# A change to a kernel

A Trainium2 kernel in Tile for eight cores. Each change is traced through the code before it is run; then its result is given, and at the end why.

## The inputs

From the reference program:

~~~python
D_MODEL = 1024
BATCH = 1
SEQ = 256
DEPTH = 2
CHUNK = 64
Q_BLOCK = 128
MLA_HEADS = 8
MLA_Q_LORA = 384
MLA_KV_LORA = 256
MLA_NOPE_DIM = 64
MLA_ROPE_DIM = 32
MLA_V_DIM = 64
ROPE_THETA = 10000.0
SWA_Q_HEADS = 8
SWA_KV_HEADS = 2
SWA_HEAD_DIM = 64
SWA_WINDOW = 128
SWA_WINDOW_CHUNKS = SWA_WINDOW // CHUNK
DENSE_FF = 2816
N_EXPERTS = 8
TOP_K = 2
EXPERT_FF = 3584
N_DENSE = (DEPTH + 1) // 2
N_MOE = DEPTH // 2
N_BRANCHES = 2
RMS_EPS = 1e-6
NEG_INF = -1e30
IN_SIZES = (
    MLA_Q_LORA,
    MLA_KV_LORA,
    MLA_ROPE_DIM,
    SWA_Q_HEADS * SWA_HEAD_DIM,
    SWA_KV_HEADS * SWA_HEAD_DIM,
    SWA_KV_HEADS * SWA_HEAD_DIM,
    N_BRANCHES * D_MODEL,
)
IN_COLS = sum(IN_SIZES)
IN_OFFSETS = [int(v) for v in np.cumsum(IN_SIZES)[:-1]]
kernel_name = "hybrid_mla_swa_sink_moe_streaming"
_drawn_inputs = setup_float32
def setup_float32(seed: int = 0) -> dict:
    key = jax.random.key(0)
    ks = jax.random.split(key, 32)
    f32 = jnp.float32
    def nrm(k, shape, fan_in):
        return jax.random.normal(k, shape, f32) * (fan_in ** -0.5)
    def gain(k, shape):
        return 1.0 + 0.1 * jax.random.normal(k, shape, f32)
    return {
        "x": jax.random.normal(ks[0], (BATCH, SEQ, D_MODEL), f32),
        "g_attn_norm": gain(ks[1], (DEPTH, D_MODEL)),
        "w_in": nrm(ks[2], (DEPTH, D_MODEL, IN_COLS), D_MODEL),
        "b_gate": 0.1 * jax.random.normal(ks[3], (DEPTH, N_BRANCHES * D_MODEL), f32),
        "g_q_norm": gain(ks[4], (DEPTH, MLA_Q_LORA)),
        "w_q_up": nrm(ks[5], (DEPTH, MLA_Q_LORA, MLA_HEADS * (MLA_NOPE_DIM + MLA_ROPE_DIM)), MLA_Q_LORA),
        "g_kv_norm": gain(ks[6], (DEPTH, MLA_KV_LORA)),
        "w_kv_up": nrm(ks[7], (DEPTH, MLA_KV_LORA, MLA_HEADS * (MLA_NOPE_DIM + MLA_V_DIM)), MLA_KV_LORA),
        "sinks": jax.random.normal(ks[8], (DEPTH, SWA_Q_HEADS), f32),
        "w_br_mla": nrm(ks[9], (DEPTH, MLA_HEADS * MLA_V_DIM, D_MODEL), MLA_HEADS * MLA_V_DIM),
        "w_br_swa": nrm(ks[10], (DEPTH, SWA_Q_HEADS * SWA_HEAD_DIM, D_MODEL), SWA_Q_HEADS * SWA_HEAD_DIM),
        "w_out": nrm(ks[11], (DEPTH, D_MODEL, D_MODEL), D_MODEL),
        "g_ffn_norm": gain(ks[12], (DEPTH, D_MODEL)),
        "dense_w_gate": nrm(ks[13], (N_DENSE, D_MODEL, DENSE_FF), D_MODEL),
        "dense_w_up": nrm(ks[14], (N_DENSE, D_MODEL, DENSE_FF), D_MODEL),
        "dense_w_down": nrm(ks[15], (N_DENSE, DENSE_FF, D_MODEL), DENSE_FF),
        "w_router": nrm(ks[16], (N_MOE, D_MODEL, N_EXPERTS), D_MODEL),
        "moe_w_gate": nrm(ks[17], (N_MOE, N_EXPERTS, D_MODEL, EXPERT_FF), D_MODEL),
        "moe_w_up": nrm(ks[18], (N_MOE, N_EXPERTS, D_MODEL, EXPERT_FF), D_MODEL),
        "moe_w_down": nrm(ks[19], (N_MOE, N_EXPERTS, EXPERT_FF, D_MODEL), EXPERT_FF),
        "g_final": gain(ks[20], (D_MODEL,)),
    }
def setup_float32(seed=0):
    import zlib
    import numpy as np
    out = dict(_drawn_inputs(seed))
    spreads = {}
    factors = {'g_q_norm': 3.485, 'sinks': 2.873}
    for name, (base, spread) in spreads.items():
        noise = np.random.default_rng([zlib.crc32(name.encode()), seed]).standard_normal(out[name].shape)
        drawn = base * np.exp(spread * noise) if base else spread * noise
        out[name] = __import__('jax').numpy.asarray(drawn.astype(out[name].dtype))
    for name, factor in factors.items():
        out[name] = (out[name] * factor).astype(out[name].dtype)
    return out
def setup_inputs():
    return {k: jnp.asarray(v).astype(jnp.bfloat16) for k, v in setup_float32(0).items()}
~~~

## The kernel

This version passes the check below.

~~~python
import numpy as np
import ml_dtypes
from contextlib import ExitStack
import concourse.bass as bass
from concourse import mybir
F32 = mybir.dt.float32
BF = mybir.dt.bfloat16
U32 = mybir.dt.uint32
I32 = mybir.dt.int32
ALU = mybir.AluOpType
ACTF = mybir.ActivationFunctionType
AX = mybir.AxisListType
GR = [list(range(8))]
MESH = ("core_a", "core_b", "hbm")
EPS = 1e-6
C = 96
D = 1024
LN_EXP, SILU = 6, 18
RELEASE = (7, 3, 4, 6, 11, 6, 3, 8, 3, 4, 4, 99)
def input_shard_spec():
    return {
        "w_q_up": (None, None, MESH),
        "w_kv_up": (None, None, MESH),
        "g_q_norm": (None, MESH),
        "g_kv_norm": (None, MESH),
        "w_br_mla": (None, None, MESH),
        "w_br_swa": (None, None, MESH),
        "w_out": (None, None, MESH),
        "g_ffn_norm": (None, MESH),
        "sinks": (None, MESH),
        "w_router": (None, MESH, None),
        "dense_w_gate": (None, None, MESH),
        "dense_w_up": (None, None, MESH),
        "dense_w_down": (None, MESH, None),
        "moe_w_gate": (None, MESH, None, None),
        "moe_w_up": (None, MESH, None, None),
        "moe_w_down": (None, MESH, None, None),
    }
def _consts():
    p = np.arange(128)
    cb = np.zeros((128, 864), np.float32)
    cb[:, 0:128] = np.eye(128)
    cb[:, 128:256] = (p[:, None] <= p[None, :])
    for j in range(32):
        cb[96 + (j + 16) % 32, 256 + j] = 1.0
    for i in range(2):
        for t in range(16):
            cb[t::16, 288 + 32 * i + 16 * i + t] = 1.0
    ch = p // 64
    diag = np.where(ch[None, :] <= ch[:, None], 0.0, -1e30)
    cb[:, 352:480] = diag
    cb[:, 608:736] = diag
    cb[:, 736:864] = p[None, :] + 1
    cf = np.zeros((64, 512), np.float32)
    inv = 1.0 / (10000.0 ** (np.arange(0, 32, 2, dtype=np.float32) / 32))
    ang = np.arange(256, dtype=np.float32)[:, None] * inv[None, :]
    cos = np.concatenate([np.cos(ang).T, np.cos(ang).T], 0)
    sin = np.concatenate([-np.sin(ang).T, np.sin(ang).T], 0)
    cf[0:32, 0:256] = cos
    cf[32:64, 0:256] = sin
    cf[32:64, 256:512] = 2 * cos
    cf[0:32, 256:512] = 2 * sin
    pc = np.zeros((8, 128, 385), np.float32)
    for h in range(8):
        slope = np.float32(2.0 ** (-8.0 * (h + 1.0) / 8))
        for b, (qb, kb) in enumerate(((0, 0), (1, 0), (1, 1))):
            q = qb * 128 + p[:, None]
            k = kb * 128 + p[None, :]
            ok = (k // 64 <= q // 64) & (k // 64 >= q // 64 - 1)
            pc[h, :, b * 128:(b + 1) * 128] = np.where(ok, -slope * np.abs(q - k), -1e30)
        pc[h, :, 384] = h
    return cb.astype(ml_dtypes.bfloat16), cf, pc
def kernel(tc, ins, outs):
    nc = tc.nc
    out = outs[0]
    V, S, T, G = nc.vector, nc.scalar, nc.tensor, nc.gpsimd
    cb_np, cf_np, pc_np = _consts()
    cb_d = nc.inline_tensor(cb_np, name="constb")
    cf_d = nc.inline_tensor(cf_np, name="constf")
    pc_d = nc.inline_tensor(pc_np, name="constp")
    def table(n):
        S.add_instruction(mybir.InstLoadActFuncSet(act_func_set_id=n, name=nc.get_next_instruction_name(), ins=[], outs=[]))
    es = ExitStack()
    cpool = es.enter_context(tc.sbuf_pool(name="cpool", bufs=1))
    wpool = es.enter_context(tc.sbuf_pool(name="wpool", bufs=1))
    mpool = es.enter_context(tc.sbuf_pool(name="mpool", bufs=5))
    apool = es.enter_context(tc.sbuf_pool(name="apool", bufs=1))
    psum = es.enter_context(tc.psum_pool(name="psum", bufs=7))
    wpsum = es.enter_context(tc.psum_pool(name="wpsum", bufs=1))
    es.enter_context(tc.manual_schedule(engines={mybir.EngineType.PE, mybir.EngineType.Activation, mybir.EngineType.DVE, mybir.EngineType.SP}))
    def bank(name, dt=F32):
        return psum.tile([128, 512 if dt == F32 else 1024], dt, name=name, tag="bank")
    NB = {32: 24, 64: 6, 256: 7, 512: 10, 1024: 11, 2048: 3, 4096: 7}
    def act(shape, dt, name):
        n = int(np.prod(shape[1:])) * (2 if dt == BF else 4)
        c = next(x for x in sorted(NB) if n <= x)
        return apool.tile(shape, dt, name=name, tag=f"t{c}", bufs=NB[c])
    xtok = act([128, 2, D], BF, "xtok")
    nc.sync.dma_start(out=xtok[:, 0, :], in_=ins["x"][0, 0:128])
    nc.scalar.dma_start(out=xtok[:, 1, :], in_=ins["x"][0, 128:256])
    pid = nc.sync.partition_id()
    gpid = nc.gpsimd.partition_id()
    cb = cpool.tile([128, 864], BF, name="cb")
    nc.scalar.dma_start(out=cb[:], in_=cb_d[:, :])
    ident, upper, perm, sel = cb[:, 0:128], cb[:, 128:256], cb[:, 256:288], cb[:, 288:352]
    mlamask, iot = cb[:, 352:736], cb[:, 736:864]
    grow = cpool.tile([16, 128], BF, name="grow")
    nc.scalar.dma_start(out=grow[:], in_=ins["g_attn_norm"][:, :].rearrange("l (k p) -> (l k) p", p=128))
    glat = cpool.tile([128, 2], BF, name="glat")
    G.dma_start(out=glat[0:48, :], in_=ins["g_q_norm"][:, :].rearrange("l p -> p l"))
    G.dma_start(out=glat[64:96, :], in_=ins["g_kv_norm"][:, :].rearrange("l p -> p l"))
    pc = cpool.tile([128, 385], F32, name="pc")
    ecol = pc[:, 384:385]
    cf = cpool.tile([128, 512], F32, name="cf")
    qrope, krope = cf[:, 0:256], cf[:, 256:512]
    bg = cpool.tile([128, 2, 2], BF, name="bg")
    gff = cpool.tile([128, 2], BF, name="gff")
    snk = cpool.tile([128, 2], BF, name="snk")
    gfin = cpool.tile([32, D], BF, name="gfin")
    wr = cpool.tile([128, 8], BF, name="wr")
    G.dma_start(out=snk[:], in_=ins["sinks"][:, :].rearrange("l o -> (l o)").partition_broadcast(128))
    G.dma_start(out=gff[:], in_=ins["g_ffn_norm"][:, :].rearrange("l p -> p l"))
    table(LN_EXP)
    epsc = cpool.tile([128, 5], F32, name="epsc")
    for i_, N_ in enumerate((D, 384, 256)):
        V.memset(epsc[:, i_:i_ + 1], N_ * EPS)
    V.memset(epsc[:, 3:4], float(np.log(16.0)))
    V.memset(epsc[:, 4:5], float(np.log(32.0)))
    ones = cpool.tile([128, 128], BF, name="ones")
    V.memset(ones[:], 1.0)
    wsrc = cpool.tile([128, 256], BF, name="wsrc")
    V.memset(wsrc[:], 0.5)
    wps = wpsum.tile([128, 512], F32, name="wps")
    def warm(n):
        for _ in range(n):
            T.matmul(wps[:, 0:256], lhsT=wsrc[:, 0:128], rhs=wsrc[:], start=True, stop=True, skip_group_check=True)
    glf = cpool.tile([128, 2], F32, name="glf")
    V.memset(glf[:], 1.0)
    tokn = cpool.tile([1, 32], F32, name="tokn")
    W = []
    pending = []
    def wload(dst, src):
        pending.append((dst, src))
    def pump(n, after=None):
        for _ in range(min(n, len(pending))):
            dst, src = pending.pop(0)
            one = nc.sync.dma_start(out=dst, in_=src)
            if after is not None:
                tc.add_manual_dep(one.ins, after.ins.name, mybir.DependencyInfo(mybir.DependencyClass.Sync, mybir.DependencyReason.DATA), reason="behind the exchange")
    def load_attn(l):
        w = {}
        wi = ins["w_in"]
        w["L"] = wpool.tile([128, 8, 128], BF, name=f"wL{l}", tag="wL")
        w["QK"] = wpool.tile([128, 8, 128], BF, name=f"wQK{l}", tag="wQK")
        w["V"] = wpool.tile([128, 8, 64], BF, name=f"wV{l}", tag="wV")
        w["GT"] = wpool.tile([128, 8, 2, 128], BF, name=f"wGT{l}", tag="wGT")
        w["Q"] = wpool.tile([48, 8, 128], BF, name=f"wQ{l}", tag="wQ")
        w["KV"] = wpool.tile([96, 8, 128], BF, name=f"wKV{l}", tag="wKV")
        w["BM"] = wpool.tile([64, 8, 128], BF, name=f"wBM{l}", tag="wBM")
        w["BS"] = wpool.tile([64, 8, 128], BF, name=f"wBS{l}", tag="wBS")
        w["O"] = wpool.tile([128, 8, 128], BF, name=f"wO{l}", tag="wO")
        def cols(dst, off, n):
            wload(dst, wi[l, :, bass.ds(off, n)].rearrange("(k p) n -> p k n", p=128))
        if l == 0:
            V.memset(w["L"][:, :, 48:64], 0.0)
        cols(w["L"][:, :, 0:48], pid * 48, 48)
        cols(w["L"][:, :, 64:96], pid * 32 + 384, 32)
        cols(w["L"][:, :, 96:128], 640, 32)
        kvh = (pid // 4) * 64
        cols(w["QK"][:, :, 0:64], pid * 64 + 672, 64)
        cols(w["QK"][:, :, 64:128], kvh + 1184, 64)
        cols(w["V"][:], kvh + 1312, 64)
        if l == 0:
            wload(pc[:], pc_d[bass.ds(pid, 1)].rearrange("o p n -> (o p) n"))
            wload(cf[64:128], cf_d[:, :])
        wload(w["Q"][:, :, 0:96], ins["w_q_up"][l].rearrange("(r p) n -> p r n", p=48))
        wload(w["KV"][64:96], ins["w_kv_up"][l].rearrange("(r p) n -> p r n", p=32))
        cols(w["GT"][:, :, 1, :], pid * 128 + 2464, 128)
        cols(w["GT"][:, :, 0, :], pid * 128 + 1440, 128)
        wload(w["BS"][:], ins["w_br_swa"][l].rearrange("(r p) n -> p r n", p=64))
        wload(w["BM"][:], ins["w_br_mla"][l].rearrange("(r p) n -> p r n", p=64))
        wload(w["O"][:], ins["w_out"][l].rearrange("(k p) n -> p k n", p=128))
        W.append(w)
    load_attn(0)
    wdg = mpool.tile([128, 8, 352], BF, name="wdg", tag="mg")
    wdu = mpool.tile([128, 8, 352], BF, name="wdu", tag="mu")
    wdd = mpool.tile([128, 3, D], BF, name="wdd", tag="md")
    for h in range(2):
        wload(wdg[:, 4 * h:4 * h + 4, :], ins["dense_w_gate"][0, 512 * h:512 * h + 512].rearrange("(k p) n -> p k n", p=128))
        wload(wdu[:, 4 * h:4 * h + 4, :], ins["dense_w_up"][0, 512 * h:512 * h + 512].rearrange("(k p) n -> p k n", p=128))
    wload(wdd[:, 0:2, :], ins["dense_w_down"][0, 0:256].rearrange("(k p) n -> p k n", p=128))
    wload(wdd[0:96, 2, :], ins["dense_w_down"][0, 256:352])
    load_attn(1)
    MG, MU, MD = [], [], []
    for j in range(7):
        g = mpool.tile([128, 8, 512], BF, name="mg", tag="mg")
        u = mpool.tile([128, 8, 512], BF, name="mu", tag="mu")
        d = mpool.tile([128, 4, D], BF, name="md", tag="md")
        for h in range(4):
            wload(g[:, 2 * h:2 * h + 2, :], ins["moe_w_gate"][0, 0, 256 * h:256 * h + 256, 512 * j:512 * j + 512].rearrange("(k p) n -> p k n", p=128))
            wload(u[:, 2 * h:2 * h + 2, :], ins["moe_w_up"][0, 0, 256 * h:256 * h + 256, 512 * j:512 * j + 512].rearrange("(k p) n -> p k n", p=128))
        for h in range(4):
            wload(d[:, h, :], ins["moe_w_down"][0, 0, 512 * j + 128 * h:512 * j + 128 * h + 128, :])
        MG.append(g)
        MU.append(u)
        MD.append(d)
    pump(10)
    xs = act([128, 2, 128], BF, "xs")
    G.dma_start(out=bg[:, 0, :], in_=ins["b_gate"][0].rearrange("(b n) -> n b", b=2)[bass.ds(gpid * 128, 128), :])
    G.dma_start(out=bg[:, 1, :], in_=ins["b_gate"][1].rearrange("(b n) -> n b", b=2)[bass.ds(gpid * 128, 128), :])
    nstream = [0]
    nrel = [0]
    def bcast(dst, src, pattern, kind="repeat", mark=None):
        nstream[0] += 1
        n = nstream[0]
        with tc.collective(replica_groups=GR, shared_outs=[dst], sems=1, stream=f"s{n}") as cc:
            (r,) = cc.sems
            inc = cc.remote_dma_broadcast_einops(dst, src, remote_sem=r, **{kind: pattern})
            if mark is not None:
                one = G.tensor_copy(tokn[:, n:n + 1], mark)
                pump(RELEASE[nrel[0]], one)
                nrel[0] += 1
            cc.wait_inc(r, inc, acquire=[dst])
    warm(20)
    ssx = act([128, 2], F32, "ssx")
    rx = act([128, 2], F32, "rx")
    xn = act([128, 2, D], BF, "xn")
    gat = cpool.tile([128, 16], F32, name="gat")
    pgr = bank("pgr", BF)
    pt = [bank("pt", BF) for _ in range(2)]
    jnk = act([128, D], BF, "jnk")
    jnk2 = act([128, D], BF, "jnk")
    S.activation(jnk[:], xtok[:, 0, :], ACTF.Square, accum_out=ssx[:, 0:1])
    V.tensor_tensor_reduce(jnk2[:], xtok[:, 1, :], xtok[:, 1, :], 1.0, 0.0, ALU.mult, ALU.add, ssx[:, 1:2])
    for i in range(2):
        lnx = act([128, 1], F32, "lnx")
        S.activation(lnx[:], ssx[:, i:i + 1], ACTF.Ln, bias=epsc[:, 0:1])
        S.activation(rx[:, i:i + 1], lnx[:], ACTF.Exp, scale=-0.5)
        V.tensor_scalar(xn[:, i, :], xtok[:, i, :], rx[:, i:i + 1], 32.0, op0=ALU.mult, op1=ALU.mult)
    T.transpose(pgr[:, 0:16], grow[:], ident[0:16, 0:16])
    V.tensor_copy(gat[:], pgr[:, 0:16])
    V.tensor_copy(glf[0:48, :], glat[0:48, :])
    V.tensor_copy(glf[64:96, :], glat[64:96, :])
    warm(5)
    XT = act([128, 8, 256], BF, "XT")
    for i in range(2):
        for k in range(8):
            T.transpose(pt[k // 4][:, 256 * (k % 4) + 128 * i:256 * (k % 4) + 128 * i + 128], xn[:, i, 128 * k:128 * k + 128], ident)
    for k in range(8):
        src = pt[k // 4][:, 256 * (k % 4):256 * (k % 4) + 256]
        if k < 4:
            S.activation(XT[:, k, :], src, ACTF.Copy, scale=gat[:, k:k + 1])
        else:
            V.tensor_scalar(XT[:, k, :], src, gat[:, k:k + 1], None, op0=ALU.mult)
    def rsq(ps, i, shape, name, lift=None):
        ln = act(shape, F32, name + "ln")
        S.activation(ln[:], ps, ACTF.Ln, bias=epsc[0:shape[0], i:i + 1])
        t = act(shape, F32, name)
        if lift is None:
            S.activation(t[:], ln[:], ACTF.Exp, scale=-0.5)
        else:
            S.activation(t[:], ln[:], ACTF.Exp, scale=-0.5, bias=lift)
        return t
    class Soft:
        def scores(self, ps, rows, bias, scale):
            sc = self.sc = act([128, 384], F32, "sc")
            if rows is None:
                V.scalar_tensor_tensor(sc[:], ps, scale, bias, op0=ALU.mult, op1=ALU.add)
            else:
                V.scalar_tensor_tensor(sc[:, 0:128], ps[:, 0:128], rows[:, 0:1], bias[:, 0:128], op0=ALU.mult, op1=ALU.add)
                V.scalar_tensor_tensor(sc[:, 128:384], ps[:, 128:384], rows[:, 1:2], bias[:, 128:384], op0=ALU.mult, op1=ALU.add)
        def top(self, sink):
            self.sink = sink
            m = act([128, 2], F32, "mx")
            nm = self.nm = act([128, 2], F32, "nm")
            V.tensor_reduce(m[:, 0:1], self.sc[:, 0:128], axis=AX.X, op=ALU.max)
            V.tensor_reduce(m[:, 1:2], self.sc[:, 128:384], axis=AX.X, op=ALU.max)
            if sink is not None:
                V.tensor_scalar(nm[:], m[:], sink, -1.0, op0=ALU.max, op1=ALU.mult)
            else:
                V.tensor_scalar(nm[:], m[:], -1.0, None, op0=ALU.mult)
        def exps(self):
            p = self.p = act([128, 384], BF, "p")
            den = self.den = act([128, 2], F32, "den")
            nm, sc = self.nm, self.sc
            S.activation(p[:, 0:128], sc[:, 0:128], ACTF.Exp, bias=nm[:, 0:1], accum_out=den[:, 0:1])
            S.activation(p[:, 128:384], sc[:, 128:384], ACTF.Exp, bias=nm[:, 1:2], accum_out=den[:, 1:2])
            if self.sink is not None:
                self.es = act([128, 2], F32, "es")
                S.activation(self.es[:], nm[:], ACTF.Exp, bias=self.sink)
        def norm(self):
            if self.sink is not None:
                V.tensor_tensor(self.den[:], self.den[:], self.es[:], ALU.add)
            rec = act([128, 2], F32, "rec")
            V.reciprocal(rec[:], self.den[:])
            pn = self.pn = act([128, 384], BF, "pn")
            V.tensor_scalar(pn[:, 0:128], self.p[:, 0:128], rec[:, 0:1], None, op0=ALU.mult)
            V.tensor_scalar(pn[:, 128:384], self.p[:, 128:384], rec[:, 1:2], None, op0=ALU.mult)
        def turn(self):
            pt = bank("ppt", BF)
            for b in range(3):
                T.transpose(pt[:, 128 * b:128 * b + 128], self.pn[:, 128 * b:128 * b + 128], ident)
            self.pT = act([128, 384], BF, "pT")
            V.tensor_copy(self.pT[:], pt[:, 0:384])
        def values(self, vt):
            po = bank("po")
            T.matmul(po[0:64, 0:256], lhsT=vt[:, 0, :], rhs=self.pT[:, 0:256], start=True, stop=False, skip_group_check=True)
            T.matmul(po[0:64, 128:256], lhsT=vt[:, 1, :], rhs=self.pT[:, 256:384], start=False, stop=True, skip_group_check=True)
            o = act([64, 256], BF, "o")
            S.copy(o[:], po[0:64, 0:256])
            O = act([64, 8, 256], BF, "O")
            bcast(O[:], o[:], "R p f -> S p R f", mark=o[0:1, 0:1])
            return O
    def attn(l, rhs, res):
        w = W[l]
        def proj(wt, name, m=128):
            ps = bank(name)
            for k in range(8):
                T.matmul(ps[0:m, 0:256], lhsT=wt(k), rhs=rhs(k), start=(k == 0), stop=(k == 7))
            return ps
        psL = proj(lambda k: w["L"][:, k, :], "psL")
        L = act([128, 256], BF, "L")
        V.tensor_scalar(L[:], psL[:, 0:256], glf[:, l:l + 1], None, op0=ALU.mult)
        LAT = act([96, 8, 256], BF, "LAT")
        bcast(LAT[:], L[0:96, :], "R p f -> S p R f")
        lsq = act([96, 256], BF, "lsq")
        S.activation(lsq[:], psL[0:96, 0:256], ACTF.Square)
        psQK = proj(lambda k: w["QK"][:, k, :], "psQK")
        ps1 = bank("ps1")
        T.matmul(ps1[0:1, 0:256], lhsT=ones[0:48, 0:1], rhs=lsq[0:48, :], start=True, stop=True)
        T.matmul(ps1[0:1, 256:512], lhsT=ones[64:96, 0:1], rhs=lsq[64:96, :], start=True, stop=True)
        qT = act([64, 256], BF, "qT")
        kT = act([64, 256], BF, "kT")
        S.copy(qT[:], psQK[0:64, 0:256])
        S.copy(kT[:], psQK[64:128, 0:256])
        s2 = act([1, 512], BF, "s2")
        S.copy(s2[:], ps1[0:1, :])
        SS = cpool.tile([8, 512], BF, name=f"SS{l}")
        bcast(SS[:], s2[:], "R p f -> S (R p) f", mark=s2[:, 0:1])
        psP = bank("psP")
        T.matmul(psP[64:96, 0:256], lhsT=perm[96:128, :], rhs=L[96:128, :], start=True, stop=True)
        psV = proj(lambda k: w["V"][:, k, :], "psV", 64)
        psS = bank("psS")
        T.matmul(psS[:, 0:128], lhsT=qT[:, 0:128], rhs=kT[:, 0:128], start=True, stop=True)
        T.matmul(psS[:, 128:384], lhsT=qT[:, 128:256], rhs=kT[:, 0:256], start=True, stop=True)
        vT = act([64, 256], BF, "vT")
        S.copy(vT[:], psV[0:64, 0:256])
        if l == 0:
            dup_rope(0)
        KT = act([96, 256], BF, "KT")
        kr1 = act([96, 256], F32, "kr1")
        kr2 = act([96, 256], F32, "kr2")
        if l == 0:
            V.tensor_copy(snkf[:], snk[:])
            V.tensor_copy(gfff[:], gff[:])
        V.tensor_tensor(kr2[64:96, :], psP[64:96, 0:256], krope[64:96, :], ALU.mult)
        V.tensor_tensor(kr1[64:96, :], L[96:128, :], krope[96:128, :], ALU.mult)
        V.tensor_tensor(KT[64:96, :], kr1[64:96, :], kr2[64:96, :], ALU.add)
        sw = Soft()
        sw.scores(psS[:, 0:384], None, pc[:, 0:384], 0.125)
        sw.top(snkf[:, l:l + 1])
        psQ = bank("psQ")
        for r in range(8):
            T.matmul(psQ[:, 0:256], lhsT=w["Q"][:, r, :], rhs=LAT[0:48, r, :], start=(r == 0), stop=(r == 7))
        pvt = bank("pvt", BF)
        for i in range(2):
            T.transpose(pvt[:, 64 * i:64 * i + 64], vT[:, 128 * i:128 * i + 128], ident[0:64, 0:64])
        vt = act([128, 2, 64], BF, "vt")
        S.copy(vt[:], pvt[:, 0:128].rearrange("p (i d) -> p i d", i=2))
        psK = bank("psK")
        for r in range(8):
            T.matmul(psK[0:64, 0:256], lhsT=w["KV"][64:96, r, 0:64], rhs=LAT[64:96, r, :], start=(r == 0), stop=(r == 7))
        QT = act([96, 256], BF, "QT")
        S.copy(QT[0:64, :], psQ[0:64, 0:256])
        psR = bank("psR")
        T.matmul(psR[0:64, 0:256], lhsT=ones[0:8, 0:64], rhs=SS[:, 256:512], start=True, stop=True)
        for i in range(2):
            for j in range(2):
                T.matmul(psR[:, 256 + 2 * j + i:257 + 2 * j + i], lhsT=SS[:, 256 * j + 128 * i:256 * j + 128 * i + 128], rhs=ones[0:8, 0:1], start=True, stop=True)
        psVm = bank("psVm")
        for i in range(2):
            for r in range(8):
                T.matmul(psVm[:, 64 * i:64 * i + 64], lhsT=LAT[64:96, r, 128 * i:128 * i + 128], rhs=w["KV"][64:96, r, 64:128], start=(r == 0), stop=(r == 7))
        sw.exps()
        rkv = rsq(psR[0:64, 0:256], 2, [64, 256], "rkv")
        rqc = rsq(psR[:, 256:258], 1, [128, 2], "rqc")
        rkc = rsq(psR[:, 258:260], 2, [128, 2], "rkc", lift=epsc[:, 3:4])
        qr1 = act([96, 256], F32, "qr1")
        qr2 = act([96, 256], F32, "qr2")
        V.tensor_tensor(qr1[64:96, :], psQ[64:96, 0:256], qrope[64:96, :], ALU.mult)
        V.tensor_tensor(qr2[64:96, :], psQ[96:128, 0:256], qrope[96:128, :], ALU.mult)
        V.tensor_tensor(QT[64:96, :], qr1[64:96, :], qr2[64:96, :], ALU.add)
        sw.norm()
        V.scalar_tensor_tensor(KT[0:64, :], psK[0:64, 0:256], 32.0, rkv[:], op0=ALU.mult, op1=ALU.mult)
        warm(2)
        sw.turn()
        psS2 = bank("psS2")
        T.matmul(psS2[:, 0:128], lhsT=QT[:, 0:128], rhs=KT[:, 0:128], start=True, stop=True)
        T.matmul(psS2[:, 128:384], lhsT=QT[:, 128:256], rhs=KT[:, 0:256], start=True, stop=True)
        psG1 = proj(lambda k: w["GT"][:, k, 1, :], "psG")
        vm = act([128, 2, 64], BF, "vm")
        for i in range(2):
            S.activation(vm[:, i, :], psVm[:, 64 * i:64 * i + 64], ACTF.Copy, scale=rkc[:, i:i + 1])
        ml = Soft()
        ml.scores(psS2[:, 0:384], rqc, mlamask, None)
        OS = sw.values(vt)
        ml.top(None)
        ml.exps()
        if l == 0:
            V.tensor_copy(bgf[:], bg[:])
        z1 = act([128, 256], F32, "gz")
        V.tensor_scalar(z1[:], psG1[:, 0:256], bgf[:, l, 1:2], -40.0, op0=ALU.add, op1=ALU.max)
        psG0 = proj(lambda k: w["GT"][:, k, 0, :], "psG")
        z0 = act([128, 256], F32, "gz")
        warm(2)
        def sigmoid(z, name):
            e = act([128, 256], F32, "ge")
            S.activation(e[:], z[:], ACTF.Exp, scale=-1.0)
            S.activation(e[:], e[:], ACTF.Ln, bias=1.0)
            g = act([128, 256], F32, name)
            S.activation(g[:], e[:], ACTF.Exp, scale=-1.0)
            return g
        g1 = sigmoid(z1, "g1")
        ml.norm()
        ml.turn()
        V.tensor_scalar(z0[:], psG0[:, 0:256], bgf[:, l, 0:1], -40.0, op0=ALU.add, op1=ALU.max)
        OM = ml.values(vm)
        g0 = sigmoid(z0, "g0")
        xres = res()
        psB = bank("psB")
        for r in range(8):
            T.matmul(psB[:, 0:256], lhsT=w["BS"][:, r, :], rhs=OS[:, r, :], start=(r == 0), stop=(r == 7))
        ms = act([128, 256], F32, "ms")
        V.tensor_tensor(ms[:], g1[:], psB[:, 0:256], ALU.mult)
        warm(7)
        psB2 = bank("psB2")
        for r in range(8):
            T.matmul(psB2[:, 0:256], lhsT=w["BM"][:, r, :], rhs=OM[:, r, :], start=(r == 0), stop=(r == 7))
        mm = act([128, 256], F32, "mm")
        V.tensor_tensor(mm[:], g0[:], psB2[:, 0:256], ALU.mult)
        mg = act([128, 256], BF, "mgd")
        V.tensor_tensor(mg[:], mm[:], ms[:], ALU.add)
        MGt = act([128, 8, 256], BF, "MGt")
        bcast(MGt[:], mg[:], "R p f -> S p R f", mark=mg[0:1, 0:1])
        warm(18)
        psY = bank("psY")
        for r in range(8):
            T.matmul(psY[:, 0:256], lhsT=w["O"][:, r, :], rhs=MGt[:, r, :], start=(r == 0), stop=(r == 7))
        xnew = act([128, 256], F32, "xnew")
        V.tensor_tensor(xnew[:], psY[:, 0:256], xres, ALU.add)
        return xnew
    def dup_rope(l):
        w = W[l]
        S.copy(w["Q"][:, :, 96:112], w["Q"][:, :, 80:96])
        S.copy(w["Q"][:, :, 112:128], w["Q"][:, :, 64:80])
    bgf = cpool.tile([128, 2, 2], F32, name="bgf")
    snkf = cpool.tile([128, 2], F32, name="snkf")
    gfff = cpool.tile([128, 2], F32, name="gfff")
    G.dma_start(out=xs[:], in_=ins["x"][0, :, bass.ds(gpid * 128, 128)].rearrange("(i p) d -> p i d", p=128))
    def first_res():
        pxs = bank("pxs", BF)
        for i in range(2):
            T.transpose(pxs[:, 128 * i:128 * i + 128], xs[:, i, :], ident)
        xres = act([128, 256], F32, "xres")
        S.copy(xres[:], pxs[:, 0:256])
        return xres[:]
    x1 = attn(0, lambda k: XT[:, k, :], first_res)
    xg = act([128, 256], BF, "xg")
    V.tensor_scalar(xg[:], x1[:], gfff[:, 0:1], None, op0=ALU.mult)
    XT1 = act([128, 8, 256], BF, "XT1")
    bcast(XT1[:], xg[:], "R p f -> S p R f")
    sq = act([128, 256], BF, "sq")
    S.activation(sq[:], x1[:], ACTF.Square)
    ps = bank("ps1")
    T.matmul(ps[0:1, 0:256], lhsT=ones[:, 0:1], rhs=sq[:], start=True, stop=True)
    s1 = act([1, 256], BF, "s1")
    S.copy(s1[:], ps[0:1, 0:256])
    SSx = cpool.tile([8, 256], BF, name="SSx")
    bcast(SSx[:], s1[:], "R p f -> S (R p) f", mark=s1[:, 0:1])
    x1T = cpool.tile([128, 8, 32], F32, name="x1T")
    x1d = act([128, 8, 32], F32, "x1d")
    S.copy(x1d[:], x1[:].rearrange("p (s t) -> p s t", s=8))
    bcast(x1T[:], x1d[:], "R p S f -> S p R f", kind="rearrange")
    warm(12)
    pb = bank("pb")
    T.matmul(pb[:, 0:256], lhsT=ones[0:8, :], rhs=SSx[:], start=True, stop=True)
    rb1 = rsq(pb[:, 0:256], 0, [128, 256], "rb1")
    G.dma_start(out=wr[:], in_=ins["w_router"][0])
    G.dma_start(out=gfin[:], in_=ins["g_final"][:].partition_broadcast(32))
    hs = act([128, 3, 256], BF, "hs")
    MS = (128, 128, 96)
    zs, us, es_ = {}, {}, {}
    def dense_in(f, q):
        m = MS[f]
        pg = bank("pg")
        wt = (wdg, wdu)[q]
        for k in range(8):
            T.matmul(pg[0:m, 0:256], lhsT=wt[:, k, 128 * f:128 * f + m], rhs=XT1[:, k, :], start=(k == 0), stop=(k == 7))
        z = act([128, 256], F32, "zz")
        V.scalar_tensor_tensor(z[0:m], pg[0:m, 0:256], 32.0, rb1[0:m], op0=ALU.mult, op1=ALU.mult)
        if q == 0:
            e = act([128, 256], F32, "ze")
            S.activation(e[0:m], z[0:m], ACTF.Exp, scale=-1.0)
            zs[f], es_[f] = z, e
        else:
            V.tensor_tensor(z[0:m], z[0:m], zs[f][0:m], ALU.mult)
            us[f] = z
    def dense_gate(f):
        m, e = MS[f], es_[f]
        V.tensor_scalar(e[0:m], e[0:m], 1e18, None, op0=ALU.min)
        S.activation(e[0:m], e[0:m], ACTF.Ln, bias=1.0)
        S.activation(e[0:m], e[0:m], ACTF.Exp, scale=-1.0)
    def dense_out(f):
        m = MS[f]
        V.tensor_tensor(hs[0:m, f, :], us[f][0:m], es_[f][0:m], ALU.mult)
    def dense_down(f):
        m = MS[f]
        for j in range(8):
            T.matmul(pds[j // 2][:, 256 * (j % 2):256 * (j % 2) + 256], lhsT=wdd[0:m, f, 128 * j:128 * j + 128], rhs=hs[0:m, f, :], start=(f == 0 and j % 2 == 0), stop=(f == 2), skip_group_check=True)
    dense_in(0, 0)
    dense_gate(0)
    dense_in(0, 1)
    dense_in(1, 0)
    dense_out(0)
    dense_gate(1)
    dense_in(1, 1)
    dense_in(2, 0)
    dense_out(1)
    dense_gate(2)
    dense_in(2, 1)
    pds = [bank("pd") for _ in range(4)]
    dense_down(0)
    dense_out(2)
    dense_down(1)
    dense_down(2)
    dup_rope(1)
    Y = act([128, 8, 8, 32], BF, "Y")
    for jj in range(4):
        for q in range(2):
            dst = Y[:, :, 2 * jj + q, :]
            src = pds[jj][:, 256 * q:256 * q + 256].rearrange("p (s t) -> p s t", s=8)
            if q == 0:
                S.copy(dst, src)
            else:
                V.tensor_copy(dst, src)
    YR = act([128, 8, 256], BF, "YR")
    bcast(YR[:], Y[:].rearrange("p s k t -> p s (k t)"), "R p S f -> S p R f", kind="rearrange", mark=Y[0:1, 0, 7, 0:1])
    warm(18)
    psX = bank("psX")
    for r in range(8):
        T.matmul(psX[:, 0:256], lhsT=ident, rhs=YR[:, r, :], start=(r == 0), stop=(r == 7))
    x2T = act([128, 8, 32], F32, "x2T")
    V.tensor_tensor(x2T[:], psX[:, 0:256].rearrange("p (k t) -> p k t", k=8), x1T[:], ALU.add)
    sq2 = act([128, 8, 32], BF, "sq2")
    S.activation(sq2[:], x2T[:], ACTF.Square)
    psq = bank("psq")
    for k in range(8):
        T.matmul(psq[:, 0:32], lhsT=ones[:], rhs=sq2[:, k, :], start=(k == 0), stop=(k == 7))
    xg2 = act([128, 8, 32], F32, "xg2")
    V.tensor_tensor(xg2[:], x2T[:], gat[:, 8:16].unsqueeze(2).to_broadcast([128, 8, 32]), ALU.mult)
    r2 = rsq(psq[:, 0:32], 0, [128, 32], "r2")
    h2 = act([128, 8, 32], BF, "h2")
    V.scalar_tensor_tensor(h2[:], xg2[:], 32.0, r2[:].unsqueeze(1).to_broadcast([128, 8, 32]), op0=ALU.mult, op1=ALU.mult)
    HT = act([128, 8, 8, 32], BF, "HT")
    bcast(HT[:].rearrange("p r k t -> p r (k t)"), h2[:].rearrange("p k t -> p (k t)"), "R p f -> S p R f", mark=h2[0:1, 0, 0:1])
    x2c = cpool.tile([128, 8, 32], F32, name="x2c")
    x2d = act([128, 8, 32], F32, "x2d")
    S.copy(x2d[:], h2[:])
    S.copy(x2d[:], x2T[:])
    bcast(x2c[:], x2d[:], "R p S f -> S p R f", kind="rearrange")
    warm(19)
    wrg = cpool.tile([128, 8], F32, name="wrg")
    V.tensor_scalar(wrg[:], wr[:], gfff[:, 1:2], None, op0=ALU.mult)
    V.memset(W[1]["L"][:, :, 48:64], 0.0)
    x3 = attn(1, lambda k: HT[:, :, k, :], lambda: x2c[:].rearrange("p r t -> p (r t)"))
    xg3 = act([128, 256], BF, "xg3")
    V.tensor_scalar(xg3[:], x3[:], gfff[:, 1:2], None, op0=ALU.mult)
    sq3 = act([128, 256], BF, "sq3")
    S.activation(sq3[:], x3[:], ACTF.Square)
    pl = bank("pl")
    for i in range(2):
        T.matmul(pl[:, 9 * i:9 * i + 8], lhsT=x3[:, 128 * i:128 * i + 128], rhs=wrg[:], start=True, stop=True)
    for i in range(2):
        T.matmul(pl[:, 9 * i + 8:9 * i + 9], lhsT=sq3[:, 128 * i:128 * i + 128], rhs=ones[:, 0:1], start=True, stop=True)
    lp = act([128, 18], F32, "lp")
    V.tensor_copy(lp[:], pl[:, 0:18])
    LG = cpool.tile([128, 8, 18], F32, name="LG")
    bcast(LG[:], lp[:], "R p f -> S p R f")
    ph = bank("ph", BF)
    for i in range(2):
        T.transpose(ph[:, 128 * i:128 * i + 128], xg3[:, 128 * i:128 * i + 128], ident)
    hm = act([128, 256], BF, "hm")
    S.copy(hm[:], ph[:, 0:256])
    H = act([128, 8, 2, 128], BF, "H")
    bcast(H[:].rearrange("p r i d -> p r (i d)"), hm[:], "R p f -> S p R f", mark=hm[0:1, 0:1])
    x3b = act([128, 256], BF, "x3b")
    S.copy(x3b[:], x3[:])
    warm(17)
    lg = act([128, 18], F32, "lg")
    V.tensor_reduce(lg[:], LG[:].rearrange("p r f -> p f r"), axis=AX.X, op=ALU.add)
    top = act([128, 2, 8], F32, "top")
    idx = act([128, 2, 8], U32, "idx")
    for i in range(2):
        V.max(top[:, i, :], lg[:, 9 * i:9 * i + 8])
    for i in range(2):
        V.max_index(idx[:, i, :], top[:, i, :], lg[:, 9 * i:9 * i + 8])
    selm = act([128, 2, 2], F32, "selm")
    V.tensor_scalar(selm[:], idx[:, :, 0:2], ecol, None, op0=ALU.is_equal)
    mask = act([128, 2], BF, "mask")
    V.tensor_tensor(mask[:], selm[:, :, 0], selm[:, :, 1], ALU.add)
    dd = act([128, 2], F32, "dd")
    V.tensor_tensor(dd[:], top[:, :, 1], top[:, :, 0], ALU.subtract)
    pps = bank("pps")
    T.matmul(pps[:, 0:2], lhsT=upper, rhs=mask[:], start=True, stop=False, skip_group_check=True)
    T.matmul(pps[:, 1:2], lhsT=ones[:], rhs=mask[:, 0:1], start=False, stop=True, skip_group_check=True)
    T.matmul(pps[:, 2:4], lhsT=ones[:], rhs=mask[:], start=True, stop=True)
    warm(6)
    pos = act([128, 2], F32, "pos")
    V.tensor_tensor(pos[:], pps[:, 0:2], mask[:], ALU.mult)
    Pm = act([128, 2, C], BF, "Pm")
    for i in range(2):
        V.tensor_scalar(Pm[:, i, :], iot[:, 0:C], pos[:, i:i + 1], None, op0=ALU.is_equal)
    r3 = act([128, 2], F32, "r3")
    S.activation(r3[:], lg[:].rearrange("p (i f) -> p i f", i=2)[:, :, 8], ACTF.Ln, bias=epsc[:, 0:1])
    S.activation(r3[:], r3[:], ACTF.Exp, scale=-0.5)
    r32 = act([128, 2], F32, "r32")
    G.tensor_scalar(r32[:], r3[:], 32.0, None, op0=ALU.mult)
    rhi = act([128, 2, 128], BF, "rhi")
    rlo = act([128, 2, 128], BF, "rlo")
    for i in range(2):
        S.activation(rhi[:, i, :], ones[:], ACTF.Copy, scale=r32[:, i:i + 1])
    table(SILU)
    for i in range(2):
        G.tensor_scalar(rlo[:, i, :], rhi[:, i, :], -1.0, r32[:, i:i + 1], op0=ALU.mult, op1=ALU.add)
    prs = bank("prs")
    for i in range(2):
        T.matmul(prs[:, 0:C], lhsT=rhi[:, i, :], rhs=Pm[:, i, :], start=(i == 0), stop=False)
        T.matmul(prs[:, 0:C], lhsT=rlo[:, i, :], rhs=Pm[:, i, :], start=False, stop=(i == 1))
    rsl = act([128, C], F32, "rsl")
    V.tensor_tensor(dd[:], dd[:], r32[:], ALU.mult)
    th2 = act([128, 2], F32, "th2")
    S.activation(th2[:], dd[:], ACTF.Tanh, scale=0.5)
    V.tensor_copy(rsl[:], prs[:, 0:C])
    HGs = [act([128, 4, C], BF, "HG") for _ in range(2)]
    for hf in range(2):
        pg = bank("pgat")
        for kk in range(4):
            k = 4 * hf + kk
            for i in range(2):
                T.matmul(pg[:, C * kk:C * kk + C], lhsT=H[:, k, i, :], rhs=Pm[:, i, :], start=(i == 0), stop=(i == 1))
        warm(2)
        V.tensor_tensor(HGs[hf][:], pg[:, 0:4 * C].rearrange("p (k c) -> p k c", k=4), rsl[:].unsqueeze(1).to_broadcast([128, 4, C]), ALU.mult)
    PWT = act([C, 256], BF, "PWT")
    wt = act([128, 2], F32, "wt")
    PW = act([128, 2, C], BF, "PW")
    def combine_weights():
        pp = act([128, 2, 2], F32, "pp")
        V.tensor_scalar(pp[:, :, 0], th2[:], -0.5, 0.5, op0=ALU.mult, op1=ALU.add)
        V.tensor_scalar(pp[:, :, 1], th2[:], 0.5, 0.5, op0=ALU.mult, op1=ALU.add)
        wsel = act([128, 2, 2], F32, "wsel")
        V.tensor_tensor(wsel[:], selm[:], pp[:], ALU.mult)
        V.tensor_tensor(wt[:], wsel[:, :, 0], wsel[:, :, 1], ALU.add)
        for i in range(2):
            V.tensor_scalar(PW[:, i, :], Pm[:, i, :], wt[:, i:i + 1], None, op0=ALU.mult)
    def combine_turn():
        pwp = bank("pwp", BF)
        for i in range(2):
            T.transpose(pwp[0:C, 128 * i:128 * i + 128], PW[:, i, :], ident)
        V.tensor_copy(PWT[:], pwp[0:C, 0:256])
    X = act([128, 2, D], BF, "X")
    G.memset(X[:], 0.0)
    def own_columns():
        px = bank("px", BF)
        for i in range(2):
            T.transpose(px[:, 128 * i:128 * i + 128], x3b[:, 128 * i:128 * i + 128], ident)
        xt3 = act([128, 2, 128], BF, "xt3")
        V.tensor_copy(xt3[:], px[:, 0:256].rearrange("p (i d) -> p i d", i=2))
        G.dma_start(out=X[:, :, bass.ds(gpid * 128, 128)], in_=xt3[:])
    cnt = act([1, 1], I32, "cnt")
    csum = act([1, 2], F32, "csum")
    V.tensor_copy(csum[:], pps[0:1, 2:4])
    V.tensor_tensor(cnt[:], csum[:, 0:1], csum[:, 1:2], ALU.add)
    def overflow():
        load = nc.values_load(cnt[0:1, 0:1], min_val=0, max_val=256)
        with tc.If(load > C):
            posn = act([128, 2], F32, "posn")
            Pn = act([128, 2, C], BF, "Pn")
            Wn = act([128, 2, C], BF, "Wn")
            rsn = act([128, C], F32, "rsn")
            HN = [act([128, 4, C], BF, "HN") for _ in range(2)]
            WTn = act([C, 256], BF, "WTn")
            gn = act([128, 8, 128], BF, "gn")
            un = act([128, 8, 128], BF, "un")
            dn = act([128, D], BF, "dn")
            tn = act([128, C], F32, "tn")
            an = act([128, C], BF, "an")
            ysn = act([C, 512], BF, "ysn")
            yn = [bank("yn") for _ in range(2)]
            pwn = bank("pwn", BF)
            pa, pb_ = bank("pa"), bank("pb_")
            zz = act([128, C], BF, "zz")
            V.memset(zz[:], 0.0)
            for n in range(1, (256 + C - 1) // C):
                V.tensor_scalar(posn[:], pos[:], float(-C * n), None, op0=ALU.add)
                for i in range(2):
                    V.tensor_scalar(Pn[:, i, :], iot[:, 0:C], posn[:, i:i + 1], None, op0=ALU.is_equal)
                    V.tensor_scalar(Wn[:, i, :], Pn[:, i, :], wt[:, i:i + 1], None, op0=ALU.mult)
                for i in range(2):
                    T.matmul(pa[:, 0:C], lhsT=rhi[:, i, :], rhs=Pn[:, i, :], start=(i == 0), stop=False)
                    T.matmul(pa[:, 0:C], lhsT=rlo[:, i, :], rhs=Pn[:, i, :], start=False, stop=(i == 1))
                V.tensor_copy(rsn[:], pa[:, 0:C])
                for hf in range(2):
                    for kk in range(4):
                        for i in range(2):
                            T.matmul(pb_[:, C * kk:C * kk + C], lhsT=H[:, 4 * hf + kk, i, :], rhs=Pn[:, i, :], start=(i == 0), stop=(i == 1))
                    V.tensor_tensor(HN[hf][:], pb_[:, 0:4 * C].rearrange("p (k c) -> p k c", k=4), rsn[:].unsqueeze(1).to_broadcast([128, 4, C]), ALU.mult)
                for i in range(2):
                    T.transpose(pwn[0:C, 128 * i:128 * i + 128], Wn[:, i, :], ident)
                V.tensor_copy(WTn[:], pwn[0:C, 0:256])
                for h in range(2):
                    T.matmul(yn[h][0:C, :], lhsT=zz[:], rhs=H[:, 0:2].rearrange("p k i d -> p (k i d)"), start=True, stop=False)
                with tc.For_i(0, 28 * 128, 128) as fo:
                    nc.sync.dma_start(out=gn[:], in_=ins["moe_w_gate"][0, 0, :, bass.ds(fo, 128)].rearrange("(k p) n -> p k n", p=128))
                    nc.sync.dma_start(out=un[:], in_=ins["moe_w_up"][0, 0, :, bass.ds(fo, 128)].rearrange("(k p) n -> p k n", p=128))
                    nc.sync.dma_start(out=dn[:], in_=ins["moe_w_down"][0, 0, bass.ds(fo, 128), :])
                    for q, wt_ in enumerate((gn, un)):
                        for k in range(8):
                            T.matmul(pa[:, C * q:C * q + C], lhsT=wt_[:, k, :], rhs=HN[k // 4][:, k % 4, :], start=(k == 0), stop=(k == 7))
                    S.activation(tn[:], pa[:, 0:C], ACTF.Silu)
                    V.tensor_tensor(an[:], pa[:, C:2 * C], tn[:], ALU.mult)
                    for h in range(2):
                        T.matmul(yn[h][0:C, :], lhsT=an[:], rhs=dn[:, 512 * h:512 * h + 512], start=False, stop=False)
                for h in range(2):
                    T.matmul(yn[h][0:C, :], lhsT=zz[:], rhs=H[:, 0:2].rearrange("p k i d -> p (k i d)"), start=False, stop=True)
                for h in range(2):
                    V.tensor_copy(ysn[:], yn[h][0:C, :])
                    for i in range(2):
                        T.matmul(pb_[:], lhsT=WTn[:, 128 * i:128 * i + 128], rhs=ysn[:], start=True, stop=True)
                        V.tensor_tensor(X[:, i, 512 * h:512 * h + 512], X[:, i, 512 * h:512 * h + 512], pb_[:], ALU.add)
    y0, y1 = bank("y0"), bank("y1")
    prev = None
    def down(f, a):
        T.matmul(y0[0:C, :], lhsT=a[:], rhs=MD[f // 4][:, f % 4, 0:512], start=(f == 0), stop=(f == 27))
        T.matmul(y1[0:C, :], lhsT=a[:], rhs=MD[f // 4][:, f % 4, 512:1024], start=(f == 0), stop=(f == 27))
    def gate_up(fs):
        ps = [bank("pgu") for _ in fs]
        for hf in range(2):
            for f, p in zip(fs, ps):
                o = 128 * (f % 4)
                for q, wt_ in enumerate((MG[f // 4], MU[f // 4])):
                    for kk in range(4):
                        k = 4 * hf + kk
                        T.matmul(p[:, C * q:C * q + C], lhsT=wt_[:, k, o:o + 128], rhs=HGs[hf][:, kk, :], start=(q == 0 and k == 0), stop=(q == 1 and k == 7), skip_group_check=True)
        return ps
    early = gate_up((0, 1))
    for f in range(28):
        pgu = early[f] if f < 2 else gate_up((f,))[0]
        th = act([128, C], F32, "eth")
        S.activation(th[:], pgu[:, 0:C], ACTF.Silu)
        a = act([128, C], BF, "ea")
        V.tensor_tensor(a[:], pgu[:, C:2 * C], th[:], ALU.mult)
        if prev is not None:
            down(*prev)
        prev = (f, a)
        if f == 0:
            combine_weights()
        if f == 2:
            own_columns()
        if f == 3:
            combine_turn()
        if f == 20:
            overflow()
    table(LN_EXP)
    pps_ = [bank("ppart") for _ in range(4)]
    def own(q):
        T.matmul(pps_[q][:], lhsT=ident, rhs=X[:, q % 2, 512 * (q // 2):512 * (q // 2) + 512], start=True, stop=False)
    own(0)
    own(1)
    down(*prev)
    own(2)
    own(3)
    ys = [act([C, 512], BF, "ys") for _ in range(2)]
    V.tensor_copy(ys[0][:], y0[0:C, :])
    S.copy(ys[1][:], y1[0:C, :])
    PR2 = act([128, 2, 2, 512], BF, "PR2")
    PRs = []
    for h in range(2):
        PB = act([128, 2, 512], BF, "PB")
        for i in range(2):
            pp_ = pps_[2 * h + i]
            T.matmul(pp_[:], lhsT=PWT[:, 128 * i:128 * i + 128], rhs=ys[h][:], start=False, stop=True)
            if i == 0:
                S.copy(PB[:, i, :], pp_[:])
            else:
                V.tensor_copy(PB[:, i, :], pp_[:])
        PR = PR2[:, h]
        bcast(PR, PB[:], "R (S t) i d -> S (R t) i d", kind="rearrange")
        PRs.append(PR)
    warm(14)
    fg = act([32, D], F32, "fg")
    fin = act([32, D], BF, "fin")
    fsq = act([32, 512], F32, "fsq")
    acc = act([32, 6], F32, "acc")
    PARTS = [(bank("fs"), h, lo, lo + 256) for h in range(2) for lo in (0, 256)]
    for fb, h, lo, hi in PARTS:
        for i in range(2):
            T.matmul(fb[0:32, 0:hi - lo], lhsT=sel[:, 32 * i:32 * i + 32], rhs=PRs[h][:, i, lo:hi], start=(i == 0), stop=(i == 1))
    def square(q):
        fb, h, lo, hi = PARTS[q]
        S.activation(fsq[:, 0:hi - lo], fb[0:32, 0:hi - lo], ACTF.Square, accum_out=acc[:, q:q + 1])
    def gain(q):
        fb, h, lo, hi = PARTS[q]
        V.scalar_tensor_tensor(fg[:, 512 * h + lo:512 * h + hi], fb[0:32, 0:hi - lo], 32.0, gfin[:, 512 * h + lo:512 * h + hi], op0=ALU.mult, op1=ALU.mult)
    for h in range(2):
        square(2 * h)
        gain(2 * h + 1)
        square(2 * h + 1)
        gain(2 * h)
        if h == 0:
            V.tensor_scalar(acc[:, 4:5], acc[:, 0:1], acc[:, 1:2], D * EPS, op0=ALU.add, op1=ALU.add)
    V.tensor_tensor(acc[:, 5:6], acc[:, 4:5], acc[:, 2:3], ALU.add)
    rs = act([32, 1], F32, "rs")
    S.activation(rs[:], acc[:, 3:4], ACTF.Ln, bias=acc[:, 5:6])
    S.activation(rs[:], rs[:], ACTF.Exp, scale=-0.5)
    V.tensor_scalar(fin[:, 0:512], fg[:, 0:512], rs[:], None, op0=ALU.mult)
    S.activation(fin[:, 640:1024], fg[:, 640:1024], ACTF.Copy, scale=rs[:])
    V.tensor_scalar(fin[:, 512:640], fg[:, 512:640], rs[:], None, op0=ALU.mult)
    for h in range(2):
        FR = mpool.tile([32, 8, 512], BF, name="FR", tag=("mg", "mu")[h])
        bcast(FR[:], fin[:, 512 * h:512 * h + 512], "R p f -> S p R f")
        for i in range(2):
            nc.sync.dma_start(out=out[0, 128 * i:128 * i + 128, 512 * h:512 * h + 512].rearrange("(r t) d -> t r d", t=16), in_=FR[16 * i:16 * i + 16])
    assert not pending
    es.close()
~~~

## The check

Each version is built for the chip and then run in the instruction-level simulator with its race detector on. The run must end, and the outputs must be finite and agree with the reference within bounds. A version can fail by a data race, a semaphore race, a deadlock, NaN or inf, wrong values, a read of memory that it has not written, or a refusal by the build. The simulator fills memory that was never written with NaN and refuses most reads of bytes that still belong to an earlier tile. Tile gives a tile its slot at its first write; tiles of one tag take their slots in the order in which the code first writes them, while other ready work may be reordered; a deadlock over slots is found when the kernel is built. The race detector takes semaphore waits and drains, with what follows from them, as order. Queue order serves between TensorE's matmuls and transposes, except in the row-tile case below; on another engine it does not order a compute instruction's write after an earlier compute instruction's read, whatever the distance. It also counts as data races, when nothing orders them, two engines on one PSUM bank and 32-partition quadrant, reads included; two matmuls from different row tiles of one tiling mode into one bank and quadrant; and two Pool instructions in which different Q7 cores both read or both write the same 16 partitions, the cores being counted from each operand's start partition. A wait on an engine's compute instruction covers its earlier compute instructions. Most reads of SBUF or PSUM bytes last written under another tensor's name are refused, padding included.

## Change 1, to the kernel above

~~~diff
--- before.py
+++ after.py
@@ -680,6 +680,8 @@
     csum = act([1, 2], F32, "csum")
     V.tensor_copy(csum[:], pps[0:1, 2:4])
     V.tensor_tensor(cnt[:], csum[:, 0:1], csum[:, 1:2], ALU.add)
+    ncol = act([1, 1], I32, "ncol")
+    V.tensor_scalar(ncol[:], cnt[:], 1, C, op0=ALU.max, op1=ALU.min)
     def overflow():
         load = nc.values_load(cnt[0:1, 0:1], min_val=0, max_val=256)
         with tc.If(load > C):
@@ -743,17 +745,25 @@
         T.matmul(y0[0:C, :], lhsT=a[:], rhs=MD[f // 4][:, f % 4, 0:512], start=(f == 0), stop=(f == 27))
         T.matmul(y1[0:C, :], lhsT=a[:], rhs=MD[f // 4][:, f % 4, 512:1024], start=(f == 0), stop=(f == 27))
     def gate_up(fs):
-        ps = [bank("pgu") for _ in fs]
+        ps = [pgus[f % 3] for f in fs]
         for hf in range(2):
             for f, p in zip(fs, ps):
                 o = 128 * (f % 4)
                 for q, wt_ in enumerate((MG[f // 4], MU[f // 4])):
                     for kk in range(4):
                         k = 4 * hf + kk
-                        T.matmul(p[:, C * q:C * q + C], lhsT=wt_[:, k, o:o + 128], rhs=HGs[hf][:, kk, :], start=(q == 0 and k == 0), stop=(q == 1 and k == 7), skip_group_check=True)
+                        to, mov = p[:, C * q:C * q + C], HGs[hf][:, kk, :]
+                        if f >= 3:
+                            to, mov = to.shape_from_register(shp), mov.shape_from_register(shp)
+                        T.matmul(to, lhsT=wt_[:, k, o:o + 128], rhs=mov, start=(q == 0 and k == 0), stop=(q == 1 and k == 7), skip_group_check=True)
         return ps
+    pgus = [bank("pgu") for _ in range(3)]
+    shp = T.shape_register(0)
     early = gate_up((0, 1))
     for f in range(28):
+        if f == 3:
+            n_used = nc.values_load(ncol[0:1, 0:1], engines=(mybir.EngineType.PE,), min_val=1, max_val=C)
+            T.move_shape([shp], [[(1, n_used)]])
         pgu = early[f] if f < 2 else gate_up((f,))[0]
         th = act([128, C], F32, "eth")
         S.activation(th[:], pgu[:, 0:C], ACTF.Silu)
~~~

### Trace

1. Hunks in order.
 - Hunk 1 adds `ncol`, an I32 `[1, 1]` tile of 4 bytes in tag `t32` (24 slots). A Vector `tensor_scalar` writes it from `cnt`, clamped to 1..96.
 - Hunk 2a alters `gate_up`: instead of a fresh `bank("pgu")` per f it picks `pgus[f % 3]`.
 - Hunk 2b: for f >= 3 the output and the moving operand take their column count from a shape register. `start`, `stop` and `lhsT` are unchanged.
 - Hunk 2c creates three `pgu` tiles (tag `bank`, `bufs=7`) and one shape register on the tensor queue.
 - Hunk 2d: at f == 3, PE loads `ncol` and sets the register to step 1, count `n_used`.

2. `ncol`. It is written by `V.tensor_scalar(ncol[:], cnt[:], 1, C, op0=ALU.max, op1=ALU.min)`, after `V.tensor_tensor(cnt[:], ...)` on the same queue. The Trainium skill, on the Vector engine, says that engine computes in fp32 with integers exact below 2^24, so counts of at most 256 survive the clamp. The read-after-write on one queue gets its wait from Tile, since both are accesses to tracked tiles. The PE load at f == 3 is the only reader, long after the write. In `t32` it adds one short-lived tile of 4 bytes. Among tiles in use beside `ncol`, `cnt`, `selm`, `th2`, `wt` and a handful of others of at most 32 bytes sit well under 24. No suspicion remains here.

3. Do the unwritten columns of a reused bank hold bad bytes? The trips f = 0, 1, 2 go through the `else` of `if f >= 3` by keeping `to = p[:, C * q:C * q + C]`, so each of the three banks receives columns 0..191 in full. Suppose the expert has 60 tokens. At f = 3 bank 0 is rewritten in columns 0..59 and 96..155. Columns 60..95 and 156..191 keep f = 0's values. In those columns `HGs` is zero, because `Pm[:, i, c]` has no token with position c + 1 when c >= 60, so f = 0 left zeros there. Silu(0) * 0 = 0, and `a` has the zeros that the full-width version gives. f = 27 uses bank 0 in the same way. With zero tokens `n_used` is 1 and column 0 is zero as well. With 96 or more tokens every column is written. The values are the same as before.

4. Do the written-bits upset the accumulation? `start=(q == 0 and k == 0)` clears the bits of the whole 2 KiB bank on the quadrants written, not the data, as the Trainium skill's PSUM page states. For q = 1, k = 0 at f = 3 the bits of columns 96..155 are clear, so the matmul overwrites, and k = 1..7 add. Columns outside the register's count keep their data with clear bits, and Scalar and Vector read data rather than bits. That closes the numerical side, provided `shape_from_register` and `move_shape` mean what their names say; their definitions are not printed.

5. Reuse hazards on the three banks. Silu at f = 0 reads bank 0 on Scalar, and the Vector multiply reads its other half. The PE write at f = 3 is a write after both reads, in the same tile, so Tile's tracking gives PE the waits. The banks of f and f + 1 differ, so a PE write and a reader do not meet in one bank.

6. PSUM slots. The pool is `psum` with `bufs=7`, and every `bank(...)` carries tag `bank`; `wps` lies in its own pool. Count through the loop by first write:
 - `early` writes `pgus[0]` and `pgus[1]`: 2 held.
 - f = 1: `down(0, a)` writes `y0` and `y1`: 4 held.
 - f = 2: `gate_up((2,))` writes `pgus[2]`: 5 held. `own_columns` then takes `px`: 6, released after the copy to `xt3`.
 - f = 3: `combine_turn` takes `pwp`: at most 7, released after the copy to `PWT`.
 
 Older banks (`pps`, `prs`, `pgat`) have their last readers before or near this point: `pps` ends at `csum`, `prs` at `rsl`, `pgat` at `HGs`. Up to f = 3 the count fits.

7. Middle trip f = 20. `overflow()` is traced here whatever the run-time count is, since `tc.If(load > C)` is a block in the program. It declares `yn` (two), `pwn`, `pa`, `pb_`: five banks. In the earlier version, once f = 20's `pgu` had been read by Silu and by the Vector multiply, nothing touched it again. `y0` and `y1` were held for f = 27, and 2 + 5 = 7 matched `bufs=7` exactly. Now `pgus[0]`, `pgus[1]` and `pgus[2]` are also held: f = 21 uses `pgus[0]`, f = 22 `pgus[1]`, f = 23 `pgus[2]`, up to f = 27 on `pgus[0]`. The demand is 2 + 3 + 5 = 10 against 7.

8. Can the five overflow banks share the two free slots in turn? The first writes inside the block come in the order `pa` (the `rhi` matmul), `pb_` (the `H` gather), `pwn` (the transposes), `yn[0]`, `yn[1]`. `pa` takes slot 6 and `pb_` takes slot 7. `pwn` then needs a slot while `pa` is still to be written in `for q, wt_ in enumerate((gn, un))`, and `pb_` in `T.matmul(pb_[:], lhsT=WTn[...])`. `for n in range(1, 3)` uses all of them again in a second trip. Neither can be released before `pwn` is written.

9. Can a `pgu`, `y0` or `y1` be released first? Their remaining accesses are `gate_up((21,))` and later and `down(20, a)` and later. PE is listed in `tc.manual_schedule(engines={...PE...})`, and the instructions of an `If` are scheduled as one unit, so f = 21's matmuls cannot be moved ahead of the block's transposes. The transpose into `pwn` waits for a release that depends on PE instructions behind it. This is a cycle over slots, independent of data and timing, and one that scheduling at build meets.

10. The remaining place is after the loop. `ppart` takes four banks, the first two before `down(*prev)`. `y0` and `y1` are then held with the `pgu` tiles at their last use, and those are released after f = 27's Vector multiply. Four more plus `y0`, `y1` make 6, so this place would fit.

11. Weighing. Numbers, bits and bank reuse all close. The certain fault is in steps 7 to 9: three `pgu` banks now live across `overflow()`, which needs five of the seven slots beside `y0` and `y1`. The expected result is a slot deadlock found while the kernel is built. An unseen legality rule on the shape-register calls is the only thing that could come earlier.

Verdict before the run: it deadlocks (chance of passing: 3 in 100).

### Result

The version deadlocked.

~~~text
concourse.bass_interp.DeadlockException: Deadlock detected!
Tile pa_1961 (needed by I-1944, BassTileConditionalBlock from kernel.py::687) is waiting for a slot of tag 'bank' of pool 'psum' (bufs=7); only 5 of that tag's slots are held (by pgu_1436, pgu_1437, pgu_1438, y0_1434, y1_1435), but this control-flow block can't start until as many are free as its body uses.
If the tiles on a line above must be live at the same time, raise bufs= for their tag or give some of them another tag.
Core 0, ins I-2125, InstMatmult from kernel.py::758 deadlocked waiting for instruction I-1944, BassTileConditionalBlock from kernel.py::687 to start in instruction I-2125
Core 0, ins I-2126, InstMatmult from kernel.py::758 deadlocked waiting for instruction I-2125, InstMatmult from kernel.py::758 to start in instruction I-2126
Core 0, ins I-2127, InstMatmult from kernel.py::758 deadlocked waiting for instruction I-2126, InstMatmult from kernel.py::758 to start in instruction I-2127
Core 0, ins I-2132, InstMatmult from kernel.py::758 deadlocked waiting for instruction I-2128, InstMatmult from /op
~~~

## Trying a fix

Steps 7 to 9 found it: the message's `pgu_1436` to `pgu_1438`, `y0_1434` and `y1_1435` hold 5 of 7 slots, while block `I-1944` needs 5 and `I-2125` waits behind it. The repair here ends the three `pgu` lifetimes before `overflow()`. The message is cut at its last line.

~~~diff
--- before.py
+++ after.py
@@ -754,5 +754,5 @@
                         k = 4 * hf + kk
                         to, mov = p[:, C * q:C * q + C], HGs[hf][:, kk, :]
-                        if f >= 3:
+                        if 3 <= f <= 20 or f >= 24:
                             to, mov = to.shape_from_register(shp), mov.shape_from_register(shp)
                         T.matmul(to, lhsT=wt_[:, k, o:o + 128], rhs=mov, start=(q == 0 and k == 0), stop=(q == 1 and k == 7), skip_group_check=True)
@@ -781,4 +781,5 @@
         if f == 20:
             overflow()
+            pgus = [bank("pgu") for _ in range(3)]
     table(LN_EXP)
     pps_ = [bank("ppart") for _ in range(4)]
~~~

The old `pgu` tiles end with the reads at f = 18, 19 and 20, leaving 2 + 5 = 7 for the block. Trips 21 to 23 write all 192 columns of the new tiles before any register-width trip. At the end 5 + 2 `ppart` fill the pool, and the next `ppart` take slots whose `pgu` readers do not wait for them. The main risk is the first run of the shape register itself, including its value across the `If`; it outweighs the slot count. Chance of passing: 71 in 100.

The patched version passed the check.

The run confirms that new `pgu` tiles after `overflow()` leave the block its five slots, and that the shape-register calls build and give values within bounds in the simulator; the patched version was not run on a chip. The patch cures the shortage. It gives up the register width in trips 21 to 23, which must write all 192 columns of the new tiles first. No other printed place needs mending.

## Why change 1 failed

The deciding rule comes from the message: the block cannot start until as many slots are free as its body uses. Taking the five banks in turn therefore would not help. The matmuls that would end the `pgu` lifetimes stand behind the block on PE.

Before the change, each `pgu` was free once its trip had read it, so at f = 20 only `y0` and `y1` stood beside the block's five.

On a chip. The build stops while the instructions are being ordered, so no program exists and nothing reaches a chip.

The trace in hindsight. Step 7 decided it: "2 + 3 + 5 = 10 against 7" recounts correctly. Step 9's cycle, the block against later PE matmuls, holds in substance.

Step 8 is wrong in "`pa` takes slot 6 and `pb_` takes slot 7. `pwn` then needs a slot": the block takes none until five are free, and `pa` itself is the tile reported waiting. Step 9 repeats this with "The transpose into `pwn` waits for a release"; the whole block waits.

Step 4 left the unprinted meaning of `shape_from_register` and `move_shape` open. The patched version passes with those calls, so they build and give values within bounds in the simulator.

To carry over. When per-trip tiles of a tag become a ring held across a loop, add the ring and every other tile of that tag that is still in use after a control-flow block to all the slots of the tag that the block uses, and compare the sum with `bufs`. A block whose tiles of the tag are no more than `bufs`, as the five here, needs the slots of all the tiles first written in it free before it starts, even if those tiles could be written one after another.
